# A change to a kernel

A Trainium2 kernel in Tile. Each change is traced through the code before it is run; then its result is given, and at the end why.

## The inputs

From the reference program:

~~~python
D_MODEL = 1024
BATCH = 1
SEQ = 512
DEPTH = 1
DEC_BATCH = 1
DEC_SEQ = 32
PAST_LEN = 256
CHUNK = 64
N_META = 16
Q_BLOCK = 128
EPS = 1e-6
GLA_HEADS = 4
GLA_DK = 64
GLA_DV = 128
GLA_RANK = 16
GLA_TAU = 16.0
GLA_QK = GLA_HEADS * GLA_DK
GLA_V = GLA_HEADS * GLA_DV
FOX_HEADS = 8
FOX_DH = 64
FOX_W = FOX_HEADS * FOX_DH
FORGET_BIAS_INIT = 4.0
D_FF = 4 * D_MODEL
SPLIT_SIZES = (GLA_QK, GLA_QK, GLA_V, GLA_V, GLA_RANK, FOX_W, FOX_W, FOX_W, FOX_HEADS, D_MODEL, D_MODEL)
D_IN = GLA_QK + GLA_QK + GLA_V + GLA_V + GLA_RANK + FOX_W + FOX_W + FOX_W + FOX_HEADS + D_MODEL + D_MODEL
NEG = -1e30
kernel_name = 'hybrid_gla_fox_stream_step'
_drawn_inputs = setup_inputs
def setup_inputs(seed: int = 0) -> dict:
    key = jax.random.key(seed)
    ks = jax.random.split(key, 24)
    f32 = jnp.float32
    nrm = lambda k, shape, scale: jax.random.normal(k, shape, f32) * scale
    return {
        'x_prompt': nrm(ks[0], (BATCH, SEQ, D_MODEL), 1.0),
        'x_sample': nrm(ks[1], (DEC_BATCH, DEC_SEQ, D_MODEL), 1.0),
        'cache_fox_k': nrm(ks[2], (DEPTH, DEC_BATCH, FOX_HEADS, PAST_LEN, FOX_DH), 1.0),
        'cache_fox_v': nrm(ks[3], (DEPTH, DEC_BATCH, FOX_HEADS, PAST_LEN, FOX_DH), 1.0),
        'cache_fox_logf': jax.nn.log_sigmoid(FORGET_BIAS_INIT + nrm(ks[4], (DEPTH, DEC_BATCH, FOX_HEADS, PAST_LEN), 1.0)),
        'state_gla': nrm(ks[5], (DEPTH, DEC_BATCH, GLA_HEADS, GLA_DK, GLA_DV), 1.0),
        'meta_tokens': nrm(ks[6], (N_META, D_MODEL), 1.0),
        'norm_mix': 1.0 + nrm(ks[7], (DEPTH, D_MODEL), 0.05),
        'w_in': nrm(ks[8], (DEPTH, D_MODEL, D_IN), D_MODEL ** -0.5),
        'w_gla_gate': nrm(ks[9], (DEPTH, GLA_RANK, GLA_QK), GLA_RANK ** -0.5),
        'b_gla_gate': nrm(ks[10], (DEPTH, GLA_QK), 0.01),
        'g_gla_norm': 1.0 + nrm(ks[11], (DEPTH, GLA_DV), 0.05),
        'b_fox_forget': FORGET_BIAS_INIT + nrm(ks[12], (DEPTH, FOX_HEADS), 0.1),
        'w_branch_gla': nrm(ks[13], (DEPTH, GLA_V, D_MODEL), GLA_V ** -0.5),
        'w_branch_fox': nrm(ks[14], (DEPTH, FOX_W, D_MODEL), FOX_W ** -0.5),
        'w_out': nrm(ks[15], (DEPTH, D_MODEL, D_MODEL), D_MODEL ** -0.5),
        'norm_ffn': 1.0 + nrm(ks[16], (DEPTH, D_MODEL), 0.05),
        'w_up': nrm(ks[17], (DEPTH, D_MODEL, D_FF), D_MODEL ** -0.5),
        'w_down': nrm(ks[18], (DEPTH, D_FF, D_MODEL), D_FF ** -0.5),
        'norm_final': 1.0 + nrm(ks[19], (D_MODEL,), 0.05),
    }
def setup_inputs(seed=0):
    import zlib
    import numpy as np
    out = dict(_drawn_inputs(seed))
    spreads = {}
    factors = {'cache_fox_logf': 5.376, 'b_gla_gate': 8.0, 'g_gla_norm': 3.152}
    for name, (base, spread) in spreads.items():
        noise = np.random.default_rng([zlib.crc32(name.encode()), seed]).standard_normal(out[name].shape)
        drawn = base * np.exp(spread * noise) if base else spread * noise
        out[name] = __import__('jax').numpy.asarray(drawn.astype(out[name].dtype))
    for name, factor in factors.items():
        out[name] = (out[name] * factor).astype(out[name].dtype)
    return out
~~~

## The kernel

This version passes the check below. Parts that the changes do not touch are left out, as marked.

~~~python
from contextlib import ExitStack
import concourse.bass as bass
import concourse.tile as tile
from concourse import mybir
from concourse.masks import make_identity
from concourse._compat import with_exitstack
F32 = mybir.dt.float32
F32R = mybir.dt.float32r
BF16 = mybir.dt.bfloat16
I32 = mybir.dt.int32
AF = mybir.ActivationFunctionType
ALU = mybir.AluOpType
P = 128
D = 1024
KD = D // P
# ... lines 16 to 19 left out
H = 8
# ... lines 21 to 23 left out
EPS = 1e-6
BIG = 1e30
TOK = 576
M0 = 32
TM = TOK - M0
CUT = 320
OC = [(0, CUT - M0), (CUT - M0, TM)]
TT = [(0, 64)] + [(64 + P * i, P) for i in range(4)]
NTT = len(TT)
GQ, GK, GV, GR, GLR, FQ, FK, FV, FF, GA, GB = 0, 256, 512, 1024, 1536, 1552, 2064, 2576, 3088, 3096, 4120
KP = META
PTW = 1664
@with_exitstack
def tile_hybrid_step(
    ctx: ExitStack,
    tc: tile.TileContext,
    x_prompt, x_sample, cache_k, cache_v, cache_logf, state_gla, meta_tokens,
    norm_mix, w_in, w_gate, b_gate, g_gla, b_fox, w_bgla, w_bfox, w_out,
    norm_ffn, w_up, w_down, norm_final,
    o_yp, o_ys, o_kp, o_vp, o_lp, o_sp, o_ks, o_vs, o_ls, o_ss,
):
    nc = tc.nc
    TE, ACT, DVE, POOL, SP = nc.tensor, nc.scalar, nc.vector, nc.gpsimd, nc.sync
    cpool = ctx.enter_context(tc.tile_pool(name="cpool", bufs=1))
    spool = ctx.enter_context(tc.tile_pool(name="spool", bufs=12))
    wpool = ctx.enter_context(tc.tile_pool(name="wpool", bufs=2))
    tpool = ctx.enter_context(tc.tile_pool(name="tpool", bufs=1))
# ... lines 51 to 63 stand in the diff
    BUFS = {"blk": 12, "v": 10, "tmp": 8, "yf": 8, "t2": 4}
    def blk(shape, dtype, name, tag="blk"):
        bp = {"blk": bpool, "v": vpool, "tmp": tpool, "yf": rpool, "t2": rpool}[tag]
        return bp.tile([P] + list(shape), dtype, tag=tag, name=name, bufs=BUFS[tag])
    def tmp(shape, name, dtype=F32):
        return blk(shape, dtype, name, "tmp")
    def small(shape, name, dtype=F32):
        return spool.tile([P] + list(shape), dtype, tag="sml", name=name)
    def psm(name):
        return ps_mm.tile([P, 512], F32, tag="mm", name=name)
    def psa(name):
        return ps_aux.tile([P, 512], F32, tag="aux", name=name)
    def psv(name):
        return ps_s.tile([P, 512], F32, tag="pv", name=name)
    def pss(name):
        return ps_s.tile([P, 512], F32, tag="s", name=name, bufs=2)
    turn = [0]
    def psany(name):
        turn[0] += 1
        return (psm, psa, psm, psv, psm, psa, pss, pss)[turn[0] % 8](name)
# ... lines 84 to 87 left out
    def mm(out, lhsT, rhs, start, stop):
        return TE.matmul(out, lhsT, rhs, start=start, stop=stop, skip_group_check=True)
    def split_hi(out, in_):
        ACT.activation(out, in_, AF.Copy)
    def split_lo(out, in_, hi, eng=None):
        (eng or DVE).tensor_tensor(out, in_, hi.bitcast(F32), ALU.subtract)
    GAP_RB, GAP_GATE, GAP_DECAY, GAP_STATE, GAP_OUT, GAP_HEAD, GAP_LEAD = 8, 7, 4, 16, 12, 8, 18
    ident = cpool.tile([P, P], F32, name="ident")
    make_identity(nc, ident)
# ... lines 97 to 99 left out
    wg = tmp([256], "wg")[0:17]
# ... lines 101 to 104 left out
    xs = [wpool.tile([P, D], F32, tag="raw", name="x_t0", bufs=3)]
    SP.dma_start(xs[0][32:64, :], x_sample[0])
    for a in (0, META):
        SP.dma_start(xs[0][a: a + META, :], meta_tokens)
    g1raw = [sbpool.tile([P, 4, 280], F32, tag="sb", name=f"g1raw{u}") for u in range(2)]
    def load_g1(u):
        for (eng, dst, src, n) in ((SP, 0, GK, 256), (SP, 256, FF, 8), (SP, 264, GLR, 16)):
            eng.dma_start(
                g1raw[u][:, :, dst: dst + n],
                w_in[0, 4 * u * P: 4 * (u + 1) * P, src: src + n].rearrange("(k p) n -> p k n", p=P),
            )
    for t in range(1, NTT):
        xt = ppool.tile([P, D], F32, tag="pt", name=f"x_t{t}")
        SP.dma_start(xt, x_prompt[0, P * (t - 1): P * t, :])
        xs.append(xt)
# ... lines 120 to 122 left out
    warm = tmp([512], "warm", BF16)
    DVE.memset(warm, 0.0)
    pw = psm("ps_warm")
    for _ in range(6):
        mm(pw, warm[:, 0:P], warm, True, True)
    ident_b = cq.tile([P, P], BF16, name="ident_b")
    POOL.tensor_copy(ident_b, ident)
    mask_b = cq.tile([P, P], BF16, name="mask_b")
    POOL.memset(mask_b, 0.0)
    POOL.affine_select(out=mask_b, in_=mask_b, pattern=[[-1, P]], compare_op=ALU.is_ge,
                       fill=BIG, base=0, channel_multiplier=1)
    rep_b = cq.tile([32, 4, 32], BF16, name="rep_b")
    for a in range(4):
        POOL.tensor_copy(rep_b[:, a, :], ident[0:32, 0:32])
    ones_dv = cq.tile([P, P], F32R, name="ones_dv")
    cmat = cq.tile([P, 220], F32R, name="cmat")
    cm = tmp([220], "cm")
# ... lines 140 to 142 left out
    POOL.affine_select(out=sufP, in_=sufP, pattern=[[-1, P]], compare_op=ALU.is_ge,
                       fill=0.0, base=-1, channel_multiplier=1)
# ... lines 145 to 147 left out
    POOL.affine_select(out=sufM[0:32, :], in_=sufM[0:32, :], pattern=[[0, 64]], compare_op=ALU.is_ge,
                       fill=0.0, base=META - 1, channel_multiplier=-1)
# ... lines 150 to 153 left out
    POOL.affine_select(out=indM[0:32, :], in_=indM[0:32, :], pattern=[[0, 2]], compare_op=ALU.is_ge,
                       fill=0.0, base=META - 1, channel_multiplier=-1)
    ones = cq.tile([P, P], F32, name="ones")
    POOL.memset(ones, 1.0)
    ones_d = cpool.tile([P, P], F32, name="ones_d")
    POOL.memset(ones_d, 1.0 / D)
    cdv = tmp([P], "cdv")
    POOL.memset(cdv, 1.0 / P)
    onerow = tmp([SEQ], "onerow")[0:H]
    POOL.memset(onerow, 1.0)
    eps_t = cpool.tile([P, 1], F32, name="eps_t")
    POOL.memset(eps_t, EPS)
# ... lines 166 to 170 left out
    def drain(steps):
        for _ in steps:
            pass
    def go(steps, n):
        for _ in range(n):
            next(steps, None)
# ... lines 177 to 179 left out
    def add_unit(key, parts):
        units.append((key, parts))
    loads = {}
    def unit_load(n):
        raw = loads[n] = wpool.tile([P, KD, P], F32, tag="raw", name=f"wr_{n}", bufs=3)
        k = 0
        for src in units[n][1]:
            kk = src.shape[0] // P
            SP.dma_start(raw[:, k: k + kk, :], src.rearrange("(k p) n -> p k n", p=P))
            k += kk
    def unit_prep(n):
        key, parts = units[n]
        if n not in loads:
            unit_load(n)
        raw = loads.pop(n)
        if parts[0].shape[0] == D and key[0] in IN_KEYS:
            POOL.tensor_tensor(raw, raw, gmix.unsqueeze(2).to_broadcast([P, KD, P]), ALU.mult)
        hi = wpool.tile([P, KD, P], F32R, tag="whi", name=f"wh_{n}", bufs=2)
        lo = wpool.tile([P, KD, P], F32R, tag="wlo", name=f"wl_{n}", bufs=2)
        split_hi(hi, raw)
        split_lo(lo, raw, hi)
        done[key] = (hi, lo)
    nxt = [0]
    def use(key, ahead=1):
        idx = [u[0] for u in units].index(key)
        while nxt[0] < len(units) and nxt[0] <= idx + ahead:
            unit_prep(nxt[0])
            nxt[0] += 1
        return done.pop(key)
    pairw = {}
# ... lines 210 to 219 stand in the diff
                              for c in range(2) for k in range(2)]
        for dst, src in ((u1[:, 0], a11), (u1[:, 1], a22), (u21[:, 0], a21), (u12[:, 0], a12)):
            SP.dma_start(dst, src.rearrange("(k p) n -> p k n", p=P))
        yield
        W = pairs[g] = {}
# ... lines 225 to 233 stand in the diff
            split_lo(l_, src, h_)
            for m, nm in enumerate(names):
                W[nm] = (h_[:, m], l_[:, m])
        s31 = t(pairw["R"], "s31", 2, F32)
        DVE.tensor_tensor(s31, u1, u21.to_broadcast([P, 2, K4, P]), ALU.add)
        yield
        s24 = t(pairw["R"], "s24", 2, F32)
        DVE.tensor_tensor(s24[:, 0], s31[:, 1], u1[:, 0], ALU.add)
# ... lines 242 to 265 stand in the diff
        yield
    def down_prep(c, d):
        n = 2 * len(CHUNKS[c])
        r0 = 256 * CHUNKS[c][0]
        final = c == NCH - 1
        if final:
            raw = wpool.tile([P, n, P], F32, tag="raw", name=f"dr{c}_{d}", bufs=3)
        else:
            raw = blk([n, P], F32, f"dr{c}_{d}", "v")
        SP.dma_start(raw, w_down[0, r0: r0 + P * n, P * d: P * d + P].rearrange("(k p) n -> p k n", p=P))
        yield
        if not final:
            pl, tag, bufs = [pairw["L"]] * 2, "dh dl".split(), 2
        elif d < 2:
            pl, tag, bufs = [wpool] * 2, "whi wlo".split(), 2
        else:
            pl, tag, bufs = [late["yp"]] * 2, "lh ll".split(), KD - 2
        hi, lo = [pl[i].tile([P, n, P], F32R, tag=tag[i], name=f"{tag[i]}{c}_{d}", bufs=bufs) for i in range(2)]
        split_hi(hi, raw)
        split_lo(lo, raw, hi)
        downs[c, d] = (hi, lo)
# ... lines 287 to 297 left out
    TAIL += [(g, d) for d in range(4, KD) for g in ("ga", "gb")]
# ... lines 299 to 302 left out
    for d in range(KD):
        add_unit(("br", d), [w_bgla[0, :, P * d: P * d + P], w_bfox[0, :, P * d: P * d + P]])
    WO_ORDER = (0, 4, 1, 5, 2, 6, 3, 7)
    for d in WO_ORDER:
        add_unit(("wo", d), wcols(w_out, P * d))
    xh = xpool.tile([P, KD, TOK], F32R, tag="x", name="xh")
    xl = xpool.tile([P, KD, TOK], F32R, tag="x", name="xl")
    pp = psa("ps_prm")
    TE.transpose(pp[:, 0:8], prm[0:8, :], ident[0:8, 0:8])
# ... lines 312 to 315 left out
    def late_params():
        pp = psa("ps_prm2")
        TE.transpose(pp[:, 0:9], prm2[0:9, :], ident[0:9, 0:9])
        DVE.tensor_copy(prmT, pp[:, 0:9])
    ss = cpool.tile([P, NTT], F32, name="ss")
    POOL.memset(ss, 0.0)
    g1h, g1l = [], []
    def prep_g1(k):
        if k % 2 == 0:
            g1h.append(blk([2, 280], F32R, f"g1h{k}", "yf"))
            g1l.append(blk([2, 280], F32R, f"g1l{k}", "yf"))
        h_, l_, raw = g1h[k // 2][:, k % 2, :], g1l[k // 2][:, k % 2, :], g1raw[k // 4][:, k % 4, :]
        ACT.activation(h_, raw, AF.Copy, scale=gmix[:, k: k + 1])
        DVE.scalar_tensor_tensor(l_, raw, gmix[:, k: k + 1], h_.bitcast(F32), ALU.mult, ALU.subtract)
    x2 = [tmp([4, P], f"x2_{i}", F32R) for i in range(2)]
    def prep_x(t):
        c0, n = TT[t]
        for hf in range(2):
            ps = psm(f"ps_x{t}_{hf}")
            pv = ps[:, : 4 * n].rearrange("p (k c) -> p k c", k=4)
            for j in range(4):
                k = 4 * hf + j
                TE.transpose(pv[:, j, :], xs[t][:n, P * k: P * k + P], ident[:n, :n])
            dh, dl = [x[:, 4 * hf: 4 * hf + 4, c0: c0 + n] for x in (xh, xl)]
# ... lines 340 to 347 left out
    def sum_squares(t):
        n = TT[t][1]
        junk = tmp([D], f"sqj{t}", BF16)
        if t in (2, 4):
            ACT.activation(junk[:n], xs[t][:n], AF.Square, accum_out=ss[:n, t: t + 1])
        else:
            DVE.tensor_tensor_reduce(junk[:n], xs[t][:n], xs[t][:n], 1.0, 0.0, ALU.mult, ALU.add, ss[:n, t: t + 1])
    def newton(out, y, ms, n, w, name):
# ... lines 356 to 358 left out
        DVE.scalar_tensor_tensor(out, a[:n], 1.5, y[:n], ALU.add, ALU.mult)
    def rsqrt(out, sumsq, n, w, name):
        ms = small([w], name + "_ms")
        DVE.tensor_scalar(ms[:n], sumsq, 1.0 / D, EPS, ALU.mult, ALU.add)
# ... lines 363 to 366 left out
    r = cpool.tile([P, NTT], F32, name="r")
    def token_tile(wh, wl, N, t, ps, kstep=KD):
        c0, n = TT[t]
        i = 0
        if t == 0:
            for b, k in [(b, k) for k0 in range(0, KD, kstep) for b in (wh, wl) for k in range(k0, k0 + kstep)]:
                mm(ps[:, :N], x2[k // 4][:, k % 4, :], b(k), i == 0, i == 2 * KD - 1)
# ... lines 374 to 376 left out
        for a, b, k in [(a, b, k) for k0 in range(0, KD, kstep) for a, b in ((xh, wh), (xl, wh), (xh, wl))
                        for k in range(k0, k0 + kstep)]:
            mm(ps[:n, :N], a[:, k, c0: c0 + n], b(k), i == 0, i == 3 * KD - 1)
            i += 1
            yield
    def evac_tok(dst, t, n, ps, N):
        if t == 0:
            half = tmp([SEQ], "half")
            ACT.activation(half[:n, :N], ps[n: 2 * n, :N], AF.Copy)
            DVE.tensor_tensor(half[:n, :N], ps[:n, :N], half[:n, :N], ALU.add)
            ACT.activation(dst, half[:n, :N], AF.Copy, scale=r[:n, t: t + 1])
        else:
            ACT.activation(dst, ps[:n, :N], AF.Copy, scale=r[:n, t: t + 1])
    def token_major(wh, wl, N, evac, name, order=range(NTT)):
        for t in order:
            n = TT[t][1]
            ps = psm(f"ps_{name}{t}")
            yield from token_tile(wh, wl, N, t, ps)
            evac(t, n, ps)
    g1t = ppool.tile([P, NTT, 284], F32, tag="pt", name="g1t")
    g1 = [g1t[:, t, :] for t in range(NTT)]
    POOL.memset(g1t[:, :, 280:281], 1.0)
    fall = cq.tile([P, NTT, H], F32, name="fall")
    POOL.memset(fall, 0.0)
    def evac_g1(t, n, ps):
        g = g1[t]
        evac_tok(g[:n, 0:280], t, n, ps, 280)
        POOL.tensor_tensor(fall[:n, t, :], g[:n, 256:264], bfb[:n, :], ALU.add)
# ... lines 405 to 407 left out
    for k in range(4, KD):
        prep_g1(k)
    g1ps = []
    for t in range(NTT):
        if t + 1 < NTT:
            prep_x(t + 1)
        g1ps.append((psa, psv, psa, pss, pss)[t](f"ps_g1{t}"))
        drain(token_tile(lambda k: g1h[k // 2][:, k % 2, :], lambda k: g1l[k // 2][:, k % 2, :], 280, t, g1ps[t], 4))
    for t in range(NTT):
        sum_squares(t)
    rsqrt(r, ss, P, NTT, "r1")
# ... lines 419 to 423 left out
    for t, (c0, n) in enumerate(TT):
        evac_g1(t, n, g1ps[t])
    def prep512(col, name, tags):
        hs, ls = [], []
        for u in range(4):
            raw = wpool.tile([P, 2, 512], F32, tag="raw", name=f"{name}raw{u}", bufs=3)
            SP.dma_start(raw, w_in[0, 2 * u * P: 2 * (u + 1) * P, col: col + 512].rearrange("(k p) n -> p k n", p=P))
            for j in range(2):
                h_ = blk([512], F32R, f"{name}h{2 * u + j}", tags[0])
                l_ = blk([512], F32R, f"{name}l{2 * u + j}", tags[1])
                g_ = gmix[:, 2 * u + j: 2 * u + j + 1]
                ACT.activation(h_, raw[:, j, :], AF.Copy, scale=g_)
                DVE.scalar_tensor_tensor(l_, raw[:, j, :], g_, h_.bitcast(F32), ALU.mult, ALU.subtract)
                hs.append(h_)
                ls.append(l_)
        return (lambda k: hs[k]), (lambda k: ls[k])
    gvh, gvl = prep512(GV, "gv", ("blk", "v"))
    gvt = [ppool.tile([P, 3, 512], F32, tag="pt", name=f"gvt{i}") for i in range(2)]
    gv = [gvt[t // 3][:, t % 3, :] for t in range(NTT)]
# ... lines 443 to 445 left out
    go(gv_steps, GAP_RB)
    rb = cq.tile([P, TOK], F32, name="rb")
    for t0, t1 in ((0, 3), (3, 5)):
        a, b = TT[t0][0], TT[t1 - 1][0] + P
        psr = pss(f"ps_rb{t0}")
        for t in range(t0, t1):
            c0, n = TT[t]
            if t % 4 == 0:
                dgs = tmp([4, P], f"dg{t}")
            dg = dgs[:, t % 4, :]
            DVE.tensor_scalar(dg[:n, :n], ident[:n, :n], r[:n, t: t + 1], None, ALU.mult)
            mm(psr[:, c0 - a: c0 - a + n], ones[:n, :], dg[:n, :n], True, True)
        ACT.activation(rb[:, a:b], psr[:, 0: b - a], AF.Copy)
    la_h = sbpool.tile([P, NTT, 256], F32R, tag="sb", name="la_h")
    la_l = sbpool.tile([P, NTT, 256], F32R, tag="sb", name="la_l")
    def gla_gate_steps(t):
        c0, n = TT[t]
        pt = psa(f"ps_glr{t}")
        TE.transpose(pt[:17, :n], g1[t][:n, 264:281], ident[:n, :n])
        gT = tmp([P], f"glrT{t}", F32R)
# ... lines 466 to 471 left out
        mm(pz[:n, 0:256], gT[0:81, :n], wgs, True, True)
        e1 = tmp([256], f"e1_{t}")
# ... lines 474 to 480 left out
    gg = [gla_gate_steps(t) for t in range(NTT)]
    for i in range(NTT + 2):
        for t in (i, i - 2):
            if 0 <= t < NTT:
                next(gg[t])
                go(gv_steps, GAP_GATE)
    def blocks_steps(key, ks, wh, wl, ah, al, spans, evac, psf, both=False):
        last = ks[-1]
        pss_ = [psf(f"ps_{key}_{ci}") for ci in range(len(spans))] if both else None
        todo = [(ci, part) for part in (0, 1) for ci in range(len(spans))] if both else \
               [(ci, part) for ci in range(len(spans)) for part in (0, 1)]
        for ci, part in todo:
            a, b = spans[ci]
            if not both and part == 0:
                ps = psf(f"ps_{key}_{ci}")
            if both:
                ps = pss_[ci]
            i = 0
            for w_, x_ in ((wh, ah), (wl, ah), (wh, al)):
                for k in ks:
                    if (k == last) == bool(part):
                        mm(ps[:, : b - a], w_[:, k, :], x_(k, a, b), part == 0 and i == 0, part == 1 and i == 2)
# ... lines 503 to 506 left out
    def blocks(*args, **kw):
        drain(blocks_steps(*args, **kw))
# ... lines 509 to 513 left out
        yield from blocks_steps("_".join(map(str, key)), range(KD), wh, wl, xhs, xls, spans, evac, psf)
    def proj(*args, **kw):
        drain(proj_steps(*args, **kw))
    pg = psv("ps_gt")
    def totals(t):
        c0, n = TT[t]
# ... lines 520 to 527 left out
    def decays(t):
        c0, n = TT[t]
# ... lines 530 to 537 left out
    def chunk_states(t):
        c0, n = TT[t]
# ... lines 540 to 546 left out
        for c in range(2):
            ch = 2 * t + c
            dst = sblk[ch // 6][:, ch % 6]
# ... lines 550 to 567 left out
    drain(gv_steps)
# ... lines 569 to 592 left out
    for t, (c0, n) in enumerate(TT):
        pl = psl[0][:H, 0:64] if t == 0 else psl[1][:H, c0 - 64: c0 - 64 + n]
# ... lines 595 to 614 left out
    def evac_fv(t, n, ps):
# ... lines 616 to 629 left out
        for g in range(2):
            src = v[:, 256 * g: 256 * g + 256].rearrange("t (h d) -> t h d", h=4)
# ... lines 632 to 655 left out
        def evac_gq(ci, a, b, ps, qa=qa, qb=qb, qs=qs):
# ... lines 657 to 674 left out
    drain(gq[0])
    drain(gq[1])
# ... lines 677 to 680 left out
    def gla_out_steps(name, w, pv, products, dsts):
# ... lines 682 to 685 left out
        sq = tmp([512], "gsq_" + name)
# ... lines 687 to 696 left out
        for dst, view in dsts:
# ... lines 698 to 714 left out
    drain(fv_steps)
# ... lines 716 to 718 left out
    def proj_fk(p):
# ... lines 720 to 731 left out
        for hh in range(2):
            own, oth = slice(64 * hh, 64 * hh + 64), slice(64 - 64 * hh, 128 - 64 * hh)
# ... lines 734 to 765 left out
    def proj_fq(p):
# ... lines 767 to 773 left out
        for hh in range(2):
            own, oth = slice(64 * hh, 64 * hh + 64), slice(64 - 64 * hh, 128 - 64 * hh)
# ... lines 776 to 787 left out
        exps.append(ACT.activation(sb, sb, AF.Exp, bias=m, scale=-1.0, accum_out=rs).ins)
# ... lines 789 to 797 left out
        for tl, src in ((ck, cache_k), (cv, cache_v)):
# ... lines 799 to 805 left out
    def sample_scores(g):
# ... lines 807 to 815 left out
        ps = psv(f"ps_sS{g}")
        for a in range(4):
# ... lines 818 to 820 left out
            mm(ps[32 * a: 32 * a + 32, 0:PAST], q_, kTs[b0: b0 + 64, a // 2, :], True, True)
            mm(ps[32 * a: 32 * a + 32, PAST: PAST + SMP], q_, kS[b0: b0 + 64, h // 2, :], True, False)
        mm(ps[:, PAST: PAST + SMP], rep_b.rearrange("p a b -> p (a b)"), mask_b[0:32, 0:32], False, True)
        sb = tmp([PAST + SMP], f"sbS{g}")
        softmax(sb, score_min(sb, 0, ps[:, 0: PAST + SMP], cb, 3.0e38, f"S{g}"), f"S{g}")
        sgs[g] = (sb, cv)
    def sample_values(g):
        sb, cv = sgs.pop(g)
        pt = psa(f"ps_ptS{g}")
        TE.transpose(pt[:, 0:P], sb[:, 0:P], ident)
        TE.transpose(pt[:, P: 2 * P], sb[:, P: 2 * P], ident)
        TE.transpose(pt[:, 2 * P: 3 * P], sb[:, 160:288], ident)
        pts = tmp([3, P], f"pts{g}")
        ACT.activation(pts, pt[:, 0:384].rearrange("p (a b) -> p a b", a=3), AF.Copy)
        yield
        for a in range(2):
# ... lines 837 to 840 left out
            for kt in range(2):
                mm(pv[:, 0:64], cv[:, kt, P * a: P * a + P], pts[:, kt, 64 * a: 64 * a + 64], kt == 0, False)
            mm(pv[:, 0:64], fvs0[0][:, P * p: P * p + P], pts[:, 2, 64 * a: 64 * a + 64], False, True)
# ... lines 844 to 852 left out
    def head_scores(h):
        p = h // 2
        cb = tmp([META + SEQ], f"cb{h}")
        SP.dma_start(cb, cPd[h].partition_broadcast(P))
        sbt = sbs[h] = sbpool.tile([P, SBO[4]], F32, tag="sb", name=f"sb{h}")
        for i in range(4):
# ... lines 859 to 863 left out
            for a, b in ([(0, w)] if i < 3 else [(0, 400), (400, 528)]):
                ps = pss(f"ps_s{h}_{i}_{a}")
                mm(ps[:, 0: b - a], q_, kh[:, a:b], True, False)
                mm(ps[:, 0: b - a], q_, kl[:, a:b], False, b < w)
                if b == w:
                    mm(ps[:, b - a - P: b - a], ident_b, mask_b, False, True)
                m = score_min(sb, a, ps[:, 0: b - a], cb, m, f"{h}_{i}_{a}")
                if b == w:
                    softmax(sb, m, f"{h}_{i}")
                yield
    def head_values(h):
        p, b0 = h // 2, 64 * (h % 2)
        ptm = ptm2[0]
        sbt = sbs.pop(h)
        pm = psa(f"ps_ptm{h}")
        for i in range(4):
            TE.transpose(pm[:, P * i: P * i + P], sbt[:, SBO[i]: SBO[i] + P], ident)
# ... lines 881 to 885 left out
        for i in range(4):
            pt = psa(f"ps_pt{h}_{i}")
            o = SBO[i] + META
            for j in range(i + 1):
                TE.transpose(pt[:, P * j: P * j + P], sbt[:, o + P * j: o + P * j + P], ident)
            src = pt[:, : P * (i + 1)].rearrange("p (j q) -> p j q", q=P)
            js = slice(i, 4 * i + 1, 3)
            dh, dl = [tl.rearrange("p (b q) -> p b q", q=P)[:, js, :] for tl in (pth, ptl)]
            ACT.activation(dh, src, AF.Copy)
            DVE.tensor_tensor(dl, src, dh.bitcast(F32), ALU.subtract)
            yield
        g, hh = h // 4, h % 4
        po = psv(f"ps_pv{h}")
        mm(po, V[0][g][:, hh, :], ptm, True, False)
        for j in range(4):
            a = 512 * j
            mm(po[:, P * j:], V[j + 1][g][:, hh, :], pth[:, a: a + SEQ - P * j], False, False)
        for j in range(4):
            a = 512 * j
            mm(po[:, P * j:], V[j + 1][g][:, hh, :], ptl[:, a: a + SEQ - P * j], False, j == 3)
        if p not in yfs:
            new_yfs(p)
        lo_ = tmp([SEQ], f"pvt{h}")
        ACT.activation(lo_[0:64, :], po[64:128, :], AF.Copy)
        DVE.tensor_tensor(yfs[p][b0: b0 + 64, SMP:], po[0:64, :], lo_[0:64, :], ALU.add)
        yield
    yfh, yfl = [None] * 4, [None] * 4
    def pair_out(p):
        yfh[p] = blk([TM], F32R, f"yfh{p}", "yf")
        yfl[p] = blk([TM], F32R, f"yfl{p}", "yf")
# ... lines 916 to 918 left out
    def gate_steps(key):
        t = blk([TM], F32, f"{key[0]}{key[1]}", "v" if key[0] != "gr" and key[1] >= 4 else "blk")
        def evac(ci, a, b, ps):
            DVE.tensor_tensor(t[:, a - M0: b - M0], ps, rb[:, a:b], ALU.mult)
        yield from proj_steps(key, evac)
        gates[key] = t
    def fill_steps():
        for key in FILL:
            if key[0] == "fk":
                yield from proj_fk(key[1])
            elif key[0] == "fq":
                yield from proj_fq(key[1])
                ready.add(key[1])
# ... lines 932 to 937 left out
    def fill(n):
        for _ in range(n):
            next(filler, None)
    def attend():
# ... lines 942 to 945 left out
        for h in range(H + 2):
# ... lines 947 to 952 left out
            elif h in (4, 7):
                X = [sv_[h // 5]] * 3
            for i in range(5):
                order += S[i: i + 1]
                if i == 0 and h > 1:
                    order.append(va[h - 2])
                    if h in (5, 9):
                        order.append((h - 3) // 2)
                order += T[i: i + 1]
                order += X[i: i + 1]
            if h in (4, 7):
                order.append((h - 3) // 2)
# ... lines 965 to 979 left out
    def sigmoid(out, in_):
        sigs.append(ACT.activation(out, in_, AF.Sigmoid).ins)
        after(sigs[-1], exps[-6:])
    ygh, ygl = [], []
    for hh in range(GH):
        drain(gate_steps(("gr", hh)))
        gr = gates.pop(("gr", hh))
        sg = tmp([TM], f"sgr{hh}")
# ... lines 988 to 990 left out
        yh, yl = blk([TM], F32R, f"ygh{hh}", "t2"), blk([TM], F32R, f"ygl{hh}", "tmp")
        split_hi(yh, gr)
        split_lo(yl, gr, yh)
        ygh.append(yh)
        ygl.append(yl)
    for key in TAIL[GH:]:
        drain(gate_steps(key))
    mh, ml = [], []
    for d in range(KD):
        sa, sb_ = gates.pop(("ga", d)), gates.pop(("gb", d))
# ... lines 1001 to 1003 left out
        def evac_a(ci, a, b, ps, sa=sa):
            DVE.tensor_tensor(sa[:, a:b], ps, sa[:, a:b], ALU.mult)
        def evac_b(ci, a, b, ps, sb_=sb_):
            DVE.tensor_tensor(sb_[:, a:b], ps, sb_[:, a:b], ALU.mult)
        blocks(f"ya{d}", range(4), wh, wl, lambda k, a, b: ygh[k][:, a:b], lambda k, a, b: ygl[k][:, a:b],
               OC, evac_a, psany)
        blocks(f"yb{d}", range(4, 8), wh, wl, lambda k, a, b: yfh[k - 4][:, a:b], lambda k, a, b: yfl[k - 4][:, a:b],
               OC, evac_b, psany)
        POOL.tensor_tensor(sa, sa, sb_, ALU.add)
        h_, l_ = [blk([TM], F32R, f"m{x}{d}", "blk" if d < 6 else "v") for x in "hl"]
        split_hi(h_, sa)
        split_lo(l_, sa, h_)
        mh.append(h_)
        ml.append(l_)
    mixR.close()
# ... lines 1019 to 1022 left out
    HT = TM // 2
    B11, BM, B21, B22, BT4, BN, BT3 = range(7)
    ffnR = ExitStack()
    hpool = pool(ffnR, "hpool", 4, "right")
    pairw["R"] = pool(ffnR, "wxr", 1, "right")
    hH = [hpool.tile([P, 7, HT], F32R, tag="hh", name=f"hh{j}") for j in range(4)]
    hL = [hpool.tile([P, 7, HT], F32R, tag="hl", name=f"hl{j}") for j in range(4)]
    hs = [None] * KD
    def halves(v):
        return v.rearrange("p (s t) -> p s t", s=2)
    def half_pair(name):
        return pairw["R"].tile([P, 2, HT], F32, tag="ur", name=name, bufs=4)
    def operands(d, late=False):
        j, g = d % 4, gffn[:, d: d + 1]
        H_, L_ = hH[j], hL[j]
        def hi(i, src):
            split_hi(H_[:, i: i + src.shape[1], :], src)
        def lo(i, src):
            split_lo(L_[:, i: i + src.shape[1], :], src, H_[:, i: i + src.shape[1], :])
        if d < 4:
            ba, bb = bts[0] = half_pair(f"ba{j}"), half_pair(f"bb{j}")
            ACT.activation(ba[:, 0, :], hs[d][:, 0:HT], AF.Copy, scale=g)
            ACT.activation(bb[:, 1, :], hs[d][:, HT:], AF.Copy, scale=g)
            DVE.tensor_tensor(ba[:, 1, :], ba[:, 0, :], bb[:, 1, :], ALU.subtract)
            hi(B11, ba)
            lo(B11, ba)
            return
        ba, bb = bts[0]
        b2 = half_pair(f"b2{j}")
# ... lines 1052 to 1096 stand in the diff
    late = {}
    def alloc_ytok():
        ffnR.close()
        yp = pool(ctx, "ypool", 1, "right")
        late["gfin"] = yp.tile([P, D], F32, name="gfin")
        POOL.dma_start(late["gfin"], norm_final.partition_broadcast(P))
# ... lines 1103 to 1118 stand in the diff
            junk = late["yp"].tile([P, 512], F32, tag="fj", name=f"fj{g}_{t}", bufs=2)
            ACT.activation(junk[:n, :w], ps[:n, :w], AF.Square, accum_out=s3[:n, t, g: g + 1])
            DVE.tensor_tensor(ytok[t][:n, P * d0: P * d1], ps[:n, :w], late["gfin"][:n, P * d0: P * d1], ALU.mult)
    s3b = cpool.tile([P, NTT], F32, name="s3b")
    def final_early(t0, t1):
        DVE.tensor_tensor(s3b[:, t0:t1], s3[:, t0:t1, 0], s3[:, t0:t1, 1], ALU.add)
        DVE.tensor_scalar(s3b[:, t0:t1], s3b[:, t0:t1], 1.0 / D, EPS, ALU.mult, ALU.add)
    def final_norm(t0, t1):
        w = t1 - t0
        y, ms, r3 = [small([w], f"r3{x}_{t0}") for x in ("y", "ms", "r")]
        for t in range(t0, t1):
            ACT.activation(y[:, t - t0: t - t0 + 1], s3[:, t, 2:3], AF.Ln, scale=1.0 / D, bias=s3b[:, t: t + 1])
        DVE.scalar_tensor_tensor(ms, s3[:, t0:t1, 2], 1.0 / D, s3b[:, t0:t1], ALU.mult, ALU.add)
        ACT.activation(y, y, AF.Exp, scale=-0.5)
        newton(r3, y, ms, P, w, f"r3{t0}")
        for t in range(t0, t1):
            n = OT[t][1]
            yt = ytok[t]
            sc = r3[:n, t - t0: t - t0 + 1]
            c1 = 600
# ... lines 1139 to 1145 stand in the diff
        for j in range(4):
# ... lines 1147 to 1158 stand in the diff
        product(X, W["a11"], B11, True)
# ... lines 1160 to 1183 stand in the diff
        go(prep, 1)
# ... lines 1185 to 1191 stand in the diff
        yield
        Y = psm(f"ps_y{g}")
        yv = Y[:, :HT]
        product(Y, W["a12"], B21, True)
        go(prep, 1)
        DVE.tensor_tensor(fa[:, 0, :], yv, fa[:, 0, :], ALU.add)
# ... lines 1198 to 1203 stand in the diff
        ACT.activation(fb[:, 0, :], xv, AF.Copy)
        DVE.scalar_tensor_tensor(fb, fb, 0.0, fb, ALU.min, ALU.mult)
        def rest():
            split_hi(uh[:, 2:4, :], fb)
            split_lo(ul[:, 2:4, :], fb, uh[:, 2:4, :])
        tail.append(rest)
        yield
    us = {}
    dn = [(c, d) for c in range(NCH) for d in range(KD)]
    dpreps = {}
    def dstart(i):
        if i < len(dn):
            dpreps[i] = down_prep(*dn[i])
            go(dpreps[i], 1)
    def u_tile(c, k):
        return [u[:, 2 * (k % 2): 2 * (k % 2) + 2, :].rearrange("p s t -> p (s t)") for u in us[CHUNKS[c][k // 2]]]
    def down(i):
        c, d = dn[i]
        if i + 1 < 8 * (NCH - 1):
            go(dpreps[i + 1], 1)
        dstart(i + 2)
        wh, wl = downs.pop((c, d))
        psf = (psa, pss)[d % 2]
        pd = [psf(f"ps_dn{c}_{d}_{ci}") for ci in range(2)]
        K = 2 * len(CHUNKS[c])
        old, new = range(K - 2), range(K - 2, K)
        for ci, ks in (((0, old), (1, old), (0, new), (1, new)) if d == 0 else ((0, range(K)), (1, range(K)))):
            a, b = OC[ci]
            for k in ks:
                uh, ul = u_tile(c, k)
                for m, (w_, x_) in enumerate(((wh, uh), (wl, uh), (wh, ul))):
                    mm(pd[ci][:, : b - a], w_[:, k, :], x_[:, a:b], k == 0 and m == 0, k == K - 1 and m == 2)
        for ci in range(2):
            evac_down(c, d, ci, pd[ci])
    def evac_down(c, d, ci, ps):
        a, b = OC[ci]
        w = b - a
        if c == 0:
            if ci == 0:
                acc[d] = blk([TM], F32, f"acc{d}", "v")
            ACT.activation(acc[d][:, a:b], ps[:, :w], AF.Copy)
# ... lines 1245 to 1265 stand in the diff
    dstart(1)
# ... lines 1267 to 1280 stand in the diff
    while tail:
# ... lines 1282 to 1287 stand in the diff
        wh, wl = downs[c, d]
        for k in ks:
            uh, ul = u_tile(c, k)
            for m, (w_, x_) in enumerate(((wh, uh), (wl, uh), (wh, ul))):
                mm(ps[:, : b - a], w_[:, k, :], x_[:, a:b], k == 0 and m == 0, k == K - 1 and m == 2)
    def last_ps(d, ci):
# ... lines 1294 to 1309 stand in the diff
    prep_last(2)
    for d in range(KD):
        if d < 2:
            ps = first[d]
            last(d, 0, ps, range(K - 2, K))
        else:
            ps = last_ps(d, 0)
            last(d, 0, ps, range(K))
        rest_a = last_evac(d, 0, ps)
        prep_last(d + 3)
        if 4 <= d < 7:
            final_part(0, [d - 4])
    for d in range(KD):
        ps = last_ps(d, 1)
        if d < KD - 1:
            last(d, 1, ps, range(K))
        else:
# ... lines 1327 to 1336 stand in the diff
            final_part(0, T1)
# ... lines 1338 to 1343 stand in the diff
        'norm_mix', 'w_in', 'w_gla_gate', 'b_gla_gate', 'g_gla_norm', 'b_fox_forget', 'w_branch_gla',
        'w_branch_fox', 'w_out', 'norm_ffn', 'w_up', 'w_down', 'norm_final']
_OUTS = [((1, 512, 1024), 'float32'), ((1, 32, 1024), 'float32'), ((1, 1, 8, 528, 64), 'float32'),
         ((1, 1, 8, 528, 64), 'float32'), ((1, 1, 8, 528), 'float32'), ((1, 1, 4, 64, 128), 'float32'),
         ((1, 1, 8, 32, 64), 'float32'), ((1, 1, 8, 32, 64), 'float32'), ((1, 1, 8, 32), 'float32'),
         ((1, 1, 4, 64, 128), 'float32')]
def kernel(**inputs):
    import numpy as _np
    import concourse.bacc as _bacc
    import concourse.tile as _tile
    from concourse import mybir as _mybir
    from concourse.bass_utils import run_bass_kernel_spmd as _run
    nc = _bacc.Bacc("TRN2", target_bir_lowering=False, num_devices=1)
    arrays, args = {}, []
    for name in _INS:
        a = _np.ascontiguousarray(inputs[name])
        arrays[f"in_{name}_dram"] = a
        args.append(nc.dram_tensor(f"in_{name}_dram", a.shape, _mybir.dt.from_np(a.dtype), kind="ExternalInput").ap())
    for i, (shape, dtype) in enumerate(_OUTS):
        dt = _mybir.dt.from_np(_np.dtype(dtype))
        args.append(nc.dram_tensor(f"out_{i}_dram", shape, dt, kind="ExternalOutput").ap())
# ... lines 1365 to 1368 left out
~~~

## The check

Each version is built for the chip and then run in the instruction-level simulator with its race detector on. The run must end, and the outputs must be finite and agree with the reference within bounds. A version can fail by a data race, a semaphore race, a deadlock, NaN or inf, wrong values, a read of memory that it has not written, or a refusal by the build. The simulator fills memory that was never written with NaN and refuses most reads of bytes that still belong to an earlier tile. Tile gives a tile its slot at its first write; tiles of one tag take their slots in the order in which the code first writes them, while other ready work may be reordered; a deadlock over slots is found when the kernel is built.

## Change 1, to the kernel above

~~~diff
--- before.py
+++ after.py
@@ -51,13 +51,13 @@
     vpool = ctx.enter_context(tc.tile_pool(name="vpool", bufs=1))
     def pool(stack, name, bufs, side):
         return stack.enter_context(tc.tile_pool(name=name, bufs=bufs, side=side, reuse_waits="tile"))
-    mixR, mixL = ExitStack(), ExitStack()
+    mixR, mixL, mixX = ExitStack(), ExitStack(), ExitStack()
     cq = pool(mixR, "cq", 1, "right")
     rpool = pool(mixR, "rpool", 1, "right")
     ppool = pool(mixR, "ppool", 4, "right")
     sbpool = pool(mixR, "sbpool", 2, "right")
-    xpool = pool(mixL, "xpool", 2, "left")
     bpool = pool(mixL, "bpool", 1, "left")
+    xpool = pool(mixX, "xpool", 2, "left")
     ps_mm = ctx.enter_context(tc.tile_pool(name="ps_mm", bufs=3, space=bass.MemoryType.PSUM))
     ps_aux = ctx.enter_context(tc.tile_pool(name="ps_aux", bufs=2, space=bass.MemoryType.PSUM))
     ps_s = ctx.enter_context(tc.tile_pool(name="ps_s", bufs=1, space=bass.MemoryType.PSUM))
@@ -210,10 +210,14 @@
     pairs = {}
     K4 = KD // 2
     def pair_prep(g):
-        u1 = wpool.tile([P, 2, K4, P], F32, tag="raw", name=f"wr1_{g}", bufs=3)
+        if g == 0:
+            u = pairw["Z"].tile([P, 4, K4, P], F32, tag="u0", name="u0", bufs=1)
+            u1, u21, u12 = u[:, 0:2], u[:, 2:3], u[:, 3:4]
+        else:
+            u1 = wpool.tile([P, 2, K4, P], F32, tag="raw", name=f"wr1_{g}", bufs=3)
         if g == 1:
             u21, u12 = [blk([1, K4, P], F32, f"wr2{x}_{g}", "v") for x in "ab"]
-        else:
+        elif g > 1:
             u2 = wpool.tile([P, 2, K4, P], F32, tag="raw", name=f"wr2_{g}", bufs=3)
             u21, u12 = u2[:, 0:1], u2[:, 1:2]
         a11, a12, a21, a22 = [w_up[0, 512 * k: 512 * k + 512, P * (2 * g + c): P * (2 * g + c) + P]
@@ -225,9 +229,8 @@
         def t(pl, tag, m=2, dtype=F32R, bufs=1):
             return pl.tile([P, m, K4, P], dtype, tag=tag, name=f"{tag}_{g}", bufs=bufs)
         def one(nm):
-            if g == 0 and nm in ("s2", "s3", "s4"):
-                return [blk([1, K4, P], F32R, f"{nm}{x}_{g}", "v") for x in "hl"]
-            return t(pairw["L"], nm + "h", 1), t(pairw["L"], nm + "l", 1)
+            pl = pairw["Z"] if g == 0 else pairw["L"]
+            return t(pl, nm + "h", 1), t(pl, nm + "l", 1)
         def split(tiles, i, names, src):
             h_, l_ = [x[:, i: i + len(names)] for x in tiles]
             split_hi(h_, src)
@@ -242,24 +245,21 @@
         if g == 0:
             DVE.tensor_tensor(s24[:, 1], s24[:, 0], u12[:, 0], ALU.add)
             yield
+            for nm, src in (("a11", u1[:, 0:1]), ("s1", s31[:, 1:2]), ("s2", s24[:, 0:1]), ("s4", s24[:, 1:2]),
+                            ("s3", s31[:, 0:1]), ("a12", u12), ("a22", u1[:, 1:2])):
+                split(one(nm), 0, [nm], src)
+                yield
+            return
         A = t(wpool, "whi", bufs=2), t(wpool, "wlo", bufs=2)
         split(A, 0, ["a11"], u1[:, 0:1])
         yield
-        if g > 0:
-            DVE.tensor_tensor(s24[:, 1], s24[:, 0], u12[:, 0], ALU.add)
+        DVE.tensor_tensor(s24[:, 1], s24[:, 0], u12[:, 0], ALU.add)
         split(A, 1, ["s1"], s31[:, 1:2])
         yield
-        if g == 0:
-            split(one("s2"), 0, ["s2"], s24[:, 0:1])
-            yield
-            split(one("s4"), 0, ["s4"], s24[:, 1:2])
-        else:
-            B = t(wpool, "whi", bufs=2), t(wpool, "wlo", bufs=2)
-            split(B, 0, ["s2", "s4"], s24)
+        B = t(wpool, "whi", bufs=2), t(wpool, "wlo", bufs=2)
+        split(B, 0, ["s2", "s4"], s24)
         yield
         split(one("s3"), 0, ["s3"], s31[:, 0:1])
-        if g == 0:
-            yield
         split(one("a12"), 0, ["a12"], u12)
         yield
         split(one("a22"), 0, ["a22"], u1[:, 1:2])
@@ -1052,45 +1052,50 @@
         ACT.activation(b2, halves(hs[d]), AF.Copy, scale=g)
         DVE.scalar_tensor_tensor(bb[:, 0, :], ba[:, 1, :], -1.0, b2[:, 1, :], ALU.mult, ALU.subtract)
         DVE.tensor_tensor(bb[:, 1, :], b2[:, 1, :], bb[:, 1, :], ALU.subtract)
-        hi(BN, bb)
-        lo(BN, bb)
-        def rest():
+        def part1():
+            hi(BN, bb)
+            lo(BN, bb)
+        def part2():
             hi(B21, b2)
             lo(B21, b2)
+        def part3():
             DVE.scalar_tensor_tensor(ba[:, 0, :], bb[:, 0, :], -1.0, b2[:, 0, :], ALU.mult, ALU.subtract)
             hi(BT4, ba[:, 0:1, :])
             lo(BT4, ba[:, 0:1, :])
         if late:
-            tail.append(rest)
+            slots.extend((part1, part2, part3))
         else:
-            rest()
+            for p_ in (part1, part2, part3):
+                p_()
     bts = [None]
     tail = []
+    slots = []
+    xres = {}
+    for d in WO_ORDER:
+        xres[d] = tmp([TM], f"xres{d}")
+        POOL.tensor_tensor(xres[d], xh[:, d, M0:].bitcast(F32), xl[:, d, M0:].bitcast(F32), ALU.add)
+    mixX.close()
+    pairw["Z"] = pool(mixL, "wz", 1, "left")
+    prep = pair_prep(0)
     for n, d in enumerate(WO_ORDER):
-        xr = tmp([TM], f"xres{d}")
-        POOL.tensor_tensor(xr, xh[:, d, M0:].bitcast(F32), xl[:, d, M0:].bitcast(F32), ALU.add)
+        xr = xres[d]
         wh, wl = use(("wo", d))
-        if n == KD - 3:
-            unit_load(nxt[0])
-            prep = pair_prep(0)
-            go(prep, 1)
-        if n == KD - 2:
-            go(prep, 2)
-        if n == KD - 1:
-            go(prep, 3)
+        go(prep, {1: 1, 2: 2, 4: 4, 6: 3}.get(n, 0))
         def evac_o(ci, a, b, ps, xr=xr):
             DVE.tensor_tensor(xr[:, a:b], ps, xr[:, a:b], ALU.add)
         blocks(f"wo{d}", range(KD), wh, wl, lambda k, a, b: mh[k][:, a:b], lambda k, a, b: ml[k][:, a:b],
                OC, evac_o, psany, both=n == 0)
         hs[d] = xr
         operands(d, n == KD - 1)
-    mixL.close()
     ffnL = ctx.enter_context(ExitStack())
-    pairw["L"] = pool(ffnL, "wxl", 1, "left")
-    upool = pool(ffnL, "upool", 4, "left")
-    fpool = pool(ffnL, "fpool", 1, "left")
+    ffn = {}
+    def ffn_pools():
+        mixL.close()
+        pairw["L"] = pool(ffnL, "wxl", 1, "left")
+        ffn["u"] = pool(ffnL, "upool", 4, "left")
+        ffn["f"] = pool(ffnL, "fpool", 1, "left")
+        ffn["r2"] = ffn["f"].tile([P, TM], F32, name="r2")
     acc = [None] * KD
-    r2 = fpool.tile([P, TM], F32, name="r2")
     OT = [(0, SMP)] + [(SMP + P * i, P) for i in range(4)]
     s3 = cpool.tile([P, NTT, 3], F32, name="s3")
     ytok = []
@@ -1103,16 +1108,20 @@
         late["yp"] = yp
         ytok.extend(yp.tile([P, D], F32, name=f"ytok{t}") for t in range(NTT))
     GRP = [(0, 4), (4, 7), (7, 8)]
+    lastps = {}
+    def final_first(tiles):
+        for t in tiles:
+            c0, n = OT[t]
+            lastps[t] = ps = (psm, psv, psm, psv, psm)[t](f"ps_fin2_{t}")
+            mm(ps[:n, 0:P], hs[KD - 1][:, c0: c0 + n], ident, True, False)
     def final_part(g, tiles, rest=None):
         d0, d1 = GRP[g]
         w = P * (d1 - d0)
         for t in tiles:
             c0, n = OT[t]
-            ps = (psm, psv, psm, psm)[t % 4](f"ps_fin{g}_{t}")
+            ps = lastps[t] if rest is not None else (psm, psv, psm, psm)[t % 4](f"ps_fin{g}_{t}")
             if rest is not None:
-                tl, a = rest
-                mm(ps[:n, 0:P], hs[d0][:, c0: c0 + n], ident, True, False)
-                mm(ps[:n, 0:P], tl[:, c0 - a: c0 - a + n], ident, False, True)
+                mm(ps[:n, 0:P], rest[t], ident, False, True)
             else:
                 for d in range(d0, d1):
                     TE.transpose(ps[:n, P * (d - d0): P * (d - d0) + P], hs[d][:, c0: c0 + n], ident)
@@ -1139,7 +1148,7 @@
             DVE.tensor_scalar(yt[:n, 0:c1], yt[:n, 0:c1], sc, None, ALU.mult)
             ACT.activation(yt[:n, c1:], yt[:n, c1:], AF.Copy, scale=sc)
             dst = o_ys[0] if t == 0 else o_yp[0, P * (t - 1): P * t, :]
-            SP.dma_start(dst, yt[:n])
+            (ACT if t == NTT - 1 else SP).dma_start(dst, yt[:n])
     POOL.memset(s3, 0.0)
     def product(ps, w, b, start):
         n = 0
@@ -1147,12 +1156,12 @@
             for w_, x_ in ((0, hH), (1, hH), (0, hL)):
                 mm(ps[:, :HT], w[w_][:, j, :], x_[j][:, b, :], start and n == 0, n == 11)
                 n += 1
+    def more():
+        if slots:
+            slots.pop(0)()
     def up_pair(g):
         nonlocal prep
         W = pairs.pop(g)
-        uh = upool.tile([P, 4, HT], F32R, tag="uh", name=f"uh{g}")
-        ul = upool.tile([P, 4, HT], F32R, tag="ul", name=f"ul{g}")
-        us[g] = (uh, ul)
         fa, fb = half_pair(f"fa{g}"), half_pair(f"fb{g}")
         X, V = psm(f"ps_x{g}"), psm(f"ps_v{g}")
         xv, vv = X[:, :HT], V[:, :HT]
@@ -1160,24 +1169,18 @@
         ACT.activation(fa[:, 0, :], xv, AF.Copy)
         while tail:
             tail.pop(0)()
-        if g == 0:
-            own, prep = prep, pair_prep(1)
-            go(prep, 1)
-            go(own, 1)
-        else:
-            drain(prep)
-            prep = pair_prep(g + 1) if g < 15 else iter(())
-            go(prep, 1)
+        more()
+        drain(prep)
+        prep = pair_prep(g + 1) if g < 15 else iter(())
+        go(prep, 1)
         yield
         product(V, W["s1"], BM, True)
         ACT.activation(fb[:, 1, :], vv, AF.Copy)
-        if g == 0:
-            go(own, 1)
+        more()
         yield
         product(X, W["s2"], BN, False)
         ACT.activation(fa[:, 1, :], xv, AF.Copy)
-        if g == 0:
-            drain(own)
+        more()
         go(prep, 1)
         yield
         product(V, W["s4"], B22, False)
@@ -1185,7 +1188,10 @@
         DVE.tensor_tensor(fa[:, 1, :], vv, fa[:, 1, :], ALU.add)
         yield
         product(X, W["s3"], BT3, False)
-        x3 = fpool.tile([P, HT], F32, tag="x3", name=f"x3_{g}", bufs=1)
+        if g == 0:
+            x3 = blk([HT], F32, "x3_0", "v")
+        else:
+            x3 = ffn["f"].tile([P, HT], F32, tag="x3", name=f"x3_{g}", bufs=1)
         go(prep, 1)
         ACT.activation(x3, xv, AF.Copy)
         DVE.tensor_tensor(fb[:, 1, :], x3, fb[:, 1, :], ALU.add)
@@ -1198,6 +1204,11 @@
         DVE.scalar_tensor_tensor(fa, fa, 0.0, fa, ALU.max, ALU.mult)
         yield
         product(X, W["a22"], BT4, False)
+        if g == 0:
+            ffn_pools()
+        uh = ffn["u"].tile([P, 4, HT], F32R, tag="uh", name=f"uh{g}")
+        ul = ffn["u"].tile([P, 4, HT], F32R, tag="ul", name=f"ul{g}")
+        us[g] = (uh, ul)
         go(prep, 1)
         split_hi(uh[:, 0:2, :], fa)
         split_lo(ul[:, 0:2, :], fa, uh[:, 0:2, :])
@@ -1245,21 +1256,21 @@
         elif c < NCH - 1:
             DVE.tensor_tensor(acc[d][:, a:b], ps[:, :w], acc[d][:, a:b], ALU.add)
             if c == NCH - 2:
-                DVE.tensor_tensor(acc[d][:, a:b], acc[d][:, a:b], r2[:, a:b], ALU.mult)
+                DVE.tensor_tensor(acc[d][:, a:b], acc[d][:, a:b], ffn["r2"][:, a:b], ALU.mult)
                 DVE.tensor_tensor(hs[d][:, a:b], acc[d][:, a:b], hs[d][:, a:b], ALU.add)
     def square(d):
         if d == 0:
-            ACT.activation(r2, hs[d], AF.Square)
+            ACT.activation(ffn["r2"], hs[d], AF.Square)
         else:
-            sq = fpool.tile([P, TM], F32, tag="dt", name=f"sq{d}", bufs=2)
+            sq = ffn["f"].tile([P, TM], F32, tag="dt", name=f"sq{d}", bufs=2)
             ACT.activation(sq, hs[d], AF.Square)
-            DVE.tensor_tensor(r2, r2, sq, ALU.add)
-    def norm2():
-        for a, b in OC:
+            DVE.tensor_tensor(ffn["r2"], ffn["r2"], sq, ALU.add)
+    def norm2(ci):
+        for a, b in OC[ci: ci + 1]:
             ps = psv(f"ps_r2_{a}")
-            mm(ps[:, : b - a], ones_d, r2[:, a:b], True, True)
-            DVE.tensor_scalar(r2[:, a:b], ps[:, : b - a], EPS, None, ALU.add)
-            DVE.reciprocal(r2[:, a:b], r2[:, a:b])
+            mm(ps[:, : b - a], ones_d, ffn["r2"][:, a:b], True, True)
+            DVE.tensor_scalar(ffn["r2"][:, a:b], ps[:, : b - a], EPS, None, ALU.add)
+            DVE.reciprocal(ffn["r2"][:, a:b], ffn["r2"][:, a:b])
     REGULAR = [{1: (0,), 3: (1,), 5: (2,), 6: (3,)}, {1: (4,), 3: (5,), 5: (6,), 6: (7,)}]
     EARLY = [{3: (0,), 5: (1,), 6: (2,)}, {1: (3,), 2: (4,), 3: (5,), 5: (6,), 6: (7,)}]
     dstart(0)
@@ -1267,14 +1278,14 @@
     for c in range(NCH):
         for jj, g in enumerate(CHUNKS[c]):
             for n, _ in enumerate(up_pair(g)):
-                if c == 0 and n == 5:
+                if c == 0 and n == 6:
                     go(dpreps[0], 1)
                 for d in (EARLY if c == 1 else REGULAR)[jj].get(n, ()) if 0 < c and jj < 2 else ():
                     down(8 * (c - 1) + d)
                     if c == 1:
                         square(d)
-                    if c == 3 and d == 2:
-                        norm2()
+                    if c == 3 and 2 <= d < 4:
+                        norm2(d - 2)
                 if jj == 2 and n in (2, 4):
                     go(dpreps[8 * c + n // 2 - 1], 1)
                     dstart(8 * c + n // 2 + 1)
@@ -1282,6 +1293,7 @@
         tail.pop(0)()
     alloc_ytok()
     c = NCH - 1
+    T0, T1 = range(3), range(3, NTT)
     K = 2 * len(CHUNKS[c])
     def last(d, ci, ps, ks):
         a, b = OC[ci]
@@ -1294,16 +1306,22 @@
         return (psa, pss)[d % 2](f"ps_dn{c}_{d}_{ci}")
     def last_evac(d, ci, ps):
         a, b = OC[ci]
-        dt_ = fpool.tile([P, TM], F32, tag="dt", name=f"dt{c}_{d}_{ci}", bufs=2)
-        DVE.tensor_tensor(dt_[:, : b - a], ps[:, : b - a], r2[:, a:b], ALU.mult)
         if d < KD - 1:
+            dt_ = ffn["f"].tile([P, TM], F32, tag="dt", name=f"dt{c}_{d}_{ci}", bufs=2)
+            DVE.tensor_tensor(dt_[:, : b - a], ps[:, : b - a], ffn["r2"][:, a:b], ALU.mult)
             DVE.tensor_tensor(hs[d][:, a:b], hs[d][:, a:b], dt_[:, : b - a], ALU.add)
-        return dt_, a
+            return
+        dt_ = ffn["f"].tile([P, TM], F32, tag="dt", name=f"dt{c}_{d}_{ci}", bufs=2)
+        out = {}
+        for t in (T0, T1)[ci]:
+            c0, n = OT[t]
+            out[t] = dt_[:, c0 - a: c0 - a + n]
+            DVE.tensor_tensor(out[t], ps[:, c0 - a: c0 - a + n], ffn["r2"][:, c0: c0 + n], ALU.mult)
+        return out
     def prep_last(d):
         if d < KD:
             go(dpreps[8 * c + d], 1)
             dstart(8 * c + d + 2)
-    T0, T1 = range(3), range(3, NTT)
     first = [last_ps(d, 0) for d in range(2)]
     for d in range(2):
         last(d, 0, first[d], range(K - 2))
@@ -1327,10 +1345,11 @@
             last(d, 1, ps, range(3))
             final_part(1, T1)
             last(d, 1, ps, range(3, K))
-            final_early(3, NTT)
+            final_first(T1)
         if d == 0:
             final_part(1, T0)
         if d == 1:
+            final_first(T0)
             final_part(2, T0, rest_a)
             final_early(0, 3)
         if d == 5:
@@ -1338,6 +1357,7 @@
         rest = last_evac(d, 1, ps)
         if d == 2:
             final_norm(0, 3)
+    final_early(3, NTT)
     final_part(2, T1, rest)
     final_norm(3, NTT)
 _INS = ['x_prompt', 'x_sample', 'cache_fox_k', 'cache_fox_v', 'cache_fox_logf', 'state_gla', 'meta_tokens',
~~~

### Trace

1. Hunks in order.
 - Pools: `xpool` moves to its own stack `mixX`, above `bpool` on the left.
 - `pair_prep`: for g=0 the source is one tile `u0` in a new pool `pairw["Z"]`, `one` takes all seven g=0 operands from it, and the g=0 branch gets its own yields and a `return`.
 - `operands`: the late work becomes `part1..3` in `slots`.
 - WO loop: all eight `xres` tiles come first, then `mixX.close()`, pool `wz`, and `go(prep, {1: 1, 2: 2, 4: 4, 6: 3}...)`. Pools `wxl`, `upool`, `fpool` and tile `r2` move into `ffn_pools()`.
 - Final stage: `final_first`/`lastps` split the last accumulation; the last tile's store moves to ACT.
 - `up_pair`: `more()` calls, `x3_0` in tag `v`, `uh`/`ul` created after the a22 product.
 - `norm2(ci)` handles one span; `go(dpreps[0],1)` moves to n==6; `last_evac` returns a dict for d=7; `final_early(3, NTT)` moves later.

2. Left stack. `mixX.close()` removes `xpool`, printed as the last left pool opened; `wz` then opens on `mixL`. Does `wz` fit? `xpool` held 2 x 8 x 576 x 4 = 36864 bytes. `wz` holds `u0`, 4 x 4 x 128 x 4 = 8192, plus 14 tiles of 1 x 4 x 128 x 4 = 2048, 28672: total 36864. The top of the left stack does not rise. The right side (`hpool`, `wxr`) keeps its tags and was already open beside xpool and bpool. Space closes exactly.

3. Are xh and xl still read after `mixX.close()`? The only printed late readers are the eight POOL adds into `xres`, emitted before it. The `u0` DMA lands on those bytes, and `wz` is built by `pool(...)` with `reuse_waits="tile"`, so the DMA waits for the adds. Lines 1019 to 1022 are left out but come before the adds, hence before the close.

4. Tag `tmp` has 8 slots and all eight go to `xres` at once. Does anything in the WO loop need another? `operands` uses `half_pair`, `blocks` uses PSUM, `unit_prep` uses `wpool`. Earlier holders such as `ygl` finish with the br loop, emitted earlier and not dependent on xres. SP's `u0` loads can wait for xres while wo loads queue behind, but xres needs only earlier work. No cycle.

5. Generator count for g=0. Yields: after the DMAs (1), after s31 (2), after s24 (3), then seven splits (4 to 10). The loop asks for 1+2+4+3 = 10, so all ten stages are emitted by n=6 and `drain(prep)` only finishes it. `pairs[0]` exists for `pairs.pop(0)`. Shapes: `u21 = u[:, 2:3]` is [P,1,4,128] and broadcasts to [P,2,4,128]; `u12[:,0]` is [P,4,128]. Each product operand a11, s1, s2, s4, s3, a12, a22 is in W.

6. Is `pairw["L"]` touched before `ffn_pools()`? Its users are `one` for g>=1 and `down_prep`. In `up_pair(0)`, pair_prep(1) advances: go 1 DMAs; at s2, s31; at s4, A and a11; at s3, s24 and s1; at a12, B; at a22, s3 and a12. The L-using `one("s3")` is the sixth step, reached in `up_pair(0)` by the `go(prep, 1)` that comes right after `ffn_pools()`. For `down_prep`, the stage after the DMA takes L; `go(dpreps[0], 1)` runs at n==6. The yields are a11 (0), s1 (1), s2 (2), s4 (3), s3 (4), a12 (5), a22 (6), and `ffn_pools()` runs after the a22 product, before yield 6. The old n==5 would have been too early; n==6 is right.

7. `ffn_pools()` closes `mixL`, with `wz` and `bpool`. All g=0 products, a22 included, are emitted before it; `fa`, `fb` live in `wxr`, `x3_0` and `dr` in vpool, `hs` in tpool. mh/ml were read in the WO loop. New tiles wait by tile. `ffn["r2"]` and `ffn["f"]` are first read later: `square` runs in c==1, and x3 for g=0 uses `blk`.

8. Late operands. `hi(B11, ba)` writes B11 and BM; part1 writes BN and BT3; part2 writes B21 and B22; part3 writes BT4. Emission: part1 after a11, part2 after s1, part3 after s2. Readers: s2 uses BN, s4 B22, s3 BT3, a12 B21, a22 BT4. Every write is emitted before its read.

9. Tag `ur` has 4 slots. Live on entry to `up_pair(0)`: ba3, bb3, b2 of d=7. fa takes the fourth. `ACT.activation(fb[:, 1, :], vv...)` is emitted after s1, before part2 and part3, yet fb needs a slot that ba3, bb3 or b2 frees only after part3's last access. Is that a slot deadlock? Formerly the whole `rest` ran before this write. Part1 to part3 read only ba, bb, b2 and hH[3] and write hH[3]/hL[3] and, in part3, ba; none needs fb, V or a later product. They are ready ACT and DVE work, which may be reordered ahead of the blocked fb write, and no earlier-ordered `ur` first write stands between. s2 needs only part1, and the second write into V (s4) follows fb's read, which does wait. fb waits for part3; part3 waits for nothing of fb. The cycle does not form, provided ready work passes the blocked write, as the check states.

10. Tag `v` (10 slots) during g=0: four m tiles, finished; dr0_0 and dr0_1; two for wr2 of g=1; one x3_0. The six former g=0 operands are gone, so pressure falls. `whi`/`wlo`: g=1's A and B take the two slots after the last wo units. `raw` no longer carries g=0 tiles, so the old `unit_load` ordering is not needed.

11. `uh`/`ul`: `us[g]` is set before yield 6 of its own pair. `down` for chunk c-1 runs in chunk c, after all its pairs are done. Their first writes stay at the same split, so slot order is as before.

12. `norm2(0)` and `norm2(1)` follow downs 2 and 3 of c==3. Is r2 used as a reciprocal sooner? Use begins at `c == NCH - 2` in evac_down. Could that be chunk 2? The old full norm came after d==2 of that same phase, so d=0 would already have used raw sums; the passing code therefore has NCH-2 >= 3, whose downs run at c==4 or later. Each span covers its own columns, the squares finish in c==1, and PSUM `pv` has one slot used in turn.

13. Final stage. Spans are OC (0,288), (288,544); OT ends at 32, 160, 288, 416, 544, so T0 and T1 split exactly. `rest_a` is the dict from d=7, ci=0, keys 0 to 2. `final_first(T0)` opens psm, psv, psm with start=True, and `final_part(2, T0, rest_a)` closes each with start=False in its own bank. The Trainium skill's PSUM page says a `first_mm` clears a bank × quadrant's bits; these tiles have separate banks, so no group is broken. For T1, psv and psm are opened after `final_part(1, T1)`, and `last_evac(7,1)` needs only DVE and dt. hs[7] is not modified by the last evacuation, so the early matmul reads the correct residual.

14. `dt` has 2 slots: rest_a's tile and (0,1)'s, then released at d==1 before `last_evac(1,1)`. `final_early(3, NTT)` reads s3 columns 0 and 1, written by parts 0 and 1; `final_norm` reads s3b after it. The ACT store of the last tile is an HWDGE queue, legal for a plain SBUF to DRAM copy.

15. Weighing. No read precedes its write, space is equal to the byte, and both context closures follow their last readers. The riskiest new access is the fb write in step 9, closed by part3's independence from fb; next is step 6, closed by the n==6 move. The forecast is that the version passes, with slot deadlock as the residual risk.

Verdict before the run: it passes the check (chance of passing: 85 in 100).

### Result

The version deadlocked.

~~~text
DeadlockException: Deadlock detected!
Tile wr1_3_5659 (needed by I-5661, InstDMACopy from kernel.py::226) is waiting for a slot of tag 'raw' of pool 'wpool' (bufs=3); all of that tag's slots are held by wr1_1_5283, wr1_2_5444, wr2_2_5445.
Tile fb0_5265 (needed by I-5302, InstActivation from kernel.py::1178) is waiting for a slot of tag 'ur' of pool 'wxr' (bufs=4); all of that tag's slots are held by b23_5253, ba3_5194, bb3_5195, fa0_5264.
If the tiles on a line above must be live at the same time, raise bufs= for their tag or give some of them another tag.
  line 1385, in kernel: with _tile.TileContext(nc) as tc:
~~~

## Trying a fix

The message's second line has the first fault: tag `ur` has 4 slots, held by `b23`, `ba3`, `bb3` and `fa0`, while I-5302 waits to write `fb0`. Step 9 counted these holders but trusted reordering. `part1` is emitted before that ACT write; `part2` and `part3`, with their own ACT splits, come after it. `part3` still reads `bb` and `b2` and writes `ba`, so no holder is released before `fb0`. The change moved them there by replacing `rest()` with `more()`. The first line, `wr1_3` waiting for `raw`, likely follows: pair 1's preparation needs tiles emitted after the blocked write. A repair can release one holder before `fb0`. `bb` needs only `part3`'s subtraction moved into `part1`; this keeps the deferred splits and adds no slot to the tight space.

~~~diff
--- before.py
+++ after.py
@@ -1056,9 +1056,9 @@
             hi(BN, bb)
             lo(BN, bb)
+            DVE.scalar_tensor_tensor(ba[:, 0, :], bb[:, 0, :], -1.0, b2[:, 0, :], ALU.mult, ALU.subtract)
         def part2():
             hi(B21, b2)
             lo(B21, b2)
         def part3():
-            DVE.scalar_tensor_tensor(ba[:, 0, :], bb[:, 0, :], -1.0, b2[:, 0, :], ALU.mult, ALU.subtract)
             hi(BT4, ba[:, 0:1, :])
             lo(BT4, ba[:, 0:1, :])
~~~

After `part1`, `bb3` has no further access, so `fb0` takes its slot; `b23`, `ba3` and `fa0` hold the other three. `part2` and `part3` then need no `ur` slot and free two before `fa1`. The moved subtraction reads the same `bb` and `b2` and overwrites `ba` after its B11 splits, so values stay. No byte is added. The remaining risk is a fault hidden behind this one, in `ffn_pools()` or the final stage; the printed lines show none. Chance of passing: 85 in 100.

The patched version passed the check.

The pass confirms that freeing one `ur` slot before the write of `fb0` is enough; engine order as the blocking link stays likely, and the patched version was not run on a chip. The patch cures the fault for the check. It gives up postponing one DVE subtraction, which now follows `part1`'s splits; all the splits stay deferred. Releasing a holder is not the only repair: `fb` of g=0 could take another tag with a free slot, such as `v` by the count of step 10.

## Why change 1 failed

The rule is that, when all of a tag's slots are held and the engines keep the written order, a first write can take a slot only when a holder's last access can run without passing that write. That the slots are all held comes from the message and from `bufs=4`; that the engines keep the written order is in neither. Before the change, `tail.pop(0)()` ran the whole `rest` ahead of the copy into `fb`.

The message does not name the link that holds the parts back. No data edge runs from `fb` to them, so the likely link is engine order: `split_hi` of `part2` is an ACT instruction emitted behind the blocked write, and the DVE subtraction stood behind the `split_lo` that needs it.

On a chip. The build stops while the instructions are being ordered, so no program exists and nothing reaches a chip.

The trace in hindsight. Step 9 went wrong. It counted the five tiles and saw that `fb` waits for `part3`, then closed with "The cycle does not form, provided ready work passes the blocked write". That proviso was assumed: "may be reordered" is not a promise that later ACT instructions overtake one that cannot get its slot. Step 9 also treated independence of data as enough, though the slots are freed only after accesses emitted later. The patched version leaves `part2` and `part3` behind the write and passes, because `bb` no longer depends on them.

Step 8 checked only that the parts precede their readers, not that the last uses of their tiles precede the next first write of the tag. Step 15 closed the risk by the same assumption. The space sum of step 2 recounts correctly, 8192 + 28672 = 36864.

To carry over. When a change postpones the last uses of tiles, list every first write of the same tag emitted before the new place. If live tiles exceed `bufs` there and the postponed work uses the blocked write's engine, or stands behind work that does, do not count on reordering to free a slot.
